# A change to a kernel

A Trainium2 kernel in raw Bass. Each change is traced through the code before it is run; then its result is given, and at the end why.

## The inputs

From the reference program:

~~~python
D_MODEL = 1024
BATCH = 1
SEQ = 256
DEPTH = 2
HEAD_DIM = 64
N_SB_HEADS = 8
N_MOBA_HEADS = 8
N_ATT_HEADS = N_SB_HEADS + N_MOBA_HEADS
ATT_W = N_ATT_HEADS * HEAD_DIM
SB_QBLOCK = 128
MOBA_BLOCK = 256
MOBA_TOPK = 3
MOBA_QBLOCK = 32
N_RET_HEADS = 4
RET_DK = D_MODEL // N_RET_HEADS
RET_DV = 2 * RET_DK
RET_QK_W = N_RET_HEADS * RET_DK
RET_V_W = N_RET_HEADS * RET_DV
RET_CHUNK = 128
D_FF = -(-8 * D_MODEL // 768) * 256
ROPE_THETA = 10000.0
NORM_EPS = 1e-6
GN_EPS = 1e-5
NEG = -1e30
N_EVEN = (DEPTH + 1) // 2
N_ODD = DEPTH // 2
CONV_WIDTH = 512
CONV_GROUPS = 8
CONV_K = 3
MLA_HEADS = 8
MLA_Q_LORA = 256
MLA_KV_LORA = 128
MLA_NOPE = 64
MLA_ROPE = 32
MLA_V = 64
MLA_QK = MLA_NOPE + MLA_ROPE
DIL_PATTERNS = ((128, 1), (512, 4), (2048, 16))
DIL_GROUPS = len(DIL_PATTERNS)
DIL_HEADS = 8
DIL_HEAD_DIM = 64
DIL_WIDTH = DIL_HEADS * DIL_HEAD_DIM
N_BRANCH = 3
Q_BLOCK = 128
EPS = 1e-6
SPLIT_POINTS = tuple(int(v) for v in np.cumsum(SPLIT_SIZES)[:-1])
def setup_inputs(seed=0):
    out = dict(first_inputs(seed))
    for name, value in second_inputs(seed + 1).items():
        if name != "x":
            out[name + "_2"] = value
    return out
def setup_inputs(seed=0):
    import zlib
    import numpy as np
    out = dict(_drawn_inputs(seed))
    spreads = {}
    factors = {'norm_g_2': 2.719,
     'b_gate_2': 2.784,
     'conv_b_2': 6.39,
     'q_a_norm_g_2': 8.0,
     'kv_a_norm_g_2': 8.0,
     'mla_q_norm_g_2': 8.0,
     'mla_k_norm_g_2': 8.0,
     'dil_q_norm_g_2': 8.0,
     'dil_k_norm_g_2': 8.0}
    for name, (base, spread) in spreads.items():
        noise = np.random.default_rng([zlib.crc32(name.encode()), seed]).standard_normal(out[name].shape)
        drawn = base * np.exp(spread * noise) if base else spread * noise
        out[name] = jnp.asarray(drawn.astype(out[name].dtype))
    for name, factor in factors.items():
        out[name] = (out[name] * factor).astype(out[name].dtype)
    return out
~~~

## The kernel

This version passes the check below. Parts that the changes do not touch are left out, as marked.

~~~python
from contextlib import ExitStack
import numpy as np
import concourse.bass as bass
from concourse import mybir
D = 1024
T = 256
P = 128
KT = D // P
HD = 64
D_FF = 2816
FT = D_FF // P
EPS = 1e-6
# ... lines 13 to 24 left out
HYB_BLOCKS = 88 + 12 + 8
# ... lines 26 to 35 left out
HYB_TILES = 88 + 24 + 8
# ... lines 37 to 106 left out
    def wait(self, n=None):
# ... lines 108 to 114 left out
def build(nc, a, out):
# ... lines 116 to 122 left out
    with ctx:
        def sb(name, shape, dt=fp32, stack=ctx):
            return stack.enter_context(nc.sbuf_tensor(name, shape, dt))
        def sem(name):
            return ctx.enter_context(nc.semaphore(name))
# ... lines 128 to 146 left out
        G = ctx.enter_context(nc.psum_tensor("G", [P, 2, 512], fp32))
        S = ctx.enter_context(nc.psum_tensor("S", [P, 3, 512], fp32))
# ... lines 149 to 227 left out
        over.close()
        sb("gap_yh", [P, 16], stack=second)
        yh = sb("yh", [P, 12, 2 * T], f32r, stack=second)
        u = yh[:, 4:12, :]
        s32 = sb("s32", [P, 32], stack=second)
        second.close()
        wuq = sn[:, :, :].rearrange("p a c -> p (a c)")[:, 0:1536].rearrange("p (k n) -> p k n", k=2)
        kpT = ua[0:32, 2:2 + T]
        ra = hpair
        gain0 = silc[:, 0:8]
        sqf = sn[:, :, :].rearrange("p a c -> p (a c)")[:, 0:KT * T].rearrange("p (k n) -> p k n", k=KT)
        wkv = pt2[:, :, :].rearrange("p a c -> p (a c)")[:, 0:1024]
        mh_stack = ExitStack()
        sb("o_gap", [P, 8], stack=mh_stack)
        for n, t in (("o_dist", [P, 1024]), ("o_bones", [P, P]), ("o_lcs", [P, 2, 2, 16]),
                     ("o_rows", [P, LAYERS2, 2, 96])):
            sb(n, t, stack=mh_stack)
        mh = sb("mh", [P, KT, 2 * T], f32r, stack=mh_stack)
        th = sb("th", [P, 6, T], stack=mh_stack)
        mg = sb("mg", [P, 2, T], stack=mh_stack)
        mh_stack.close()
        sq2 = ExitStack()
        sb("o2_gap", [P, 8], stack=sq2)
        for n, t in (("o2_dist", [P, 1024]), ("o2_bones", [P, P]), ("o2_lcs", [P, 2, 2, 16]),
                     ("o2_rows", [P, LAYERS2, 2, 96]), ("o2_dqk", [P, 24, T]), ("o2_dv", [P, 2, 1536])):
            sb(n, t, stack=sq2)
        qks = sb("qks", [P, 2, 2, 8 * 96], stack=sq2)
        sq2.close()
        w_raw = [sem(f"w_raw{i}") for i in range(4)]
        w_hi, w_lo = sem("w_hi"), sem("w_lo")
        blk_done = sem("blk_done")
        tok_done = sem("tok_done")
        slot_free = [sem(f"slot_free{i}") for i in range(4)]
        sq_ready = sem("sq_ready")
        sq_summed = sem("sq_summed")
        ss_done = sem("ss_done")
        ln_done = sem("ln_done")
        rstd_ready = sem("rstd_ready")
        t_ready = sem("t_ready")
        hi_ready = sem("hi_ready")
        h_ready = sem("h_ready")
        s_done, s_free = sem("s_done"), sem("s_free")
        t_done, t_free = sem("t_done"), sem("t_free")
        o_done, o_free = sem("o_done"), sem("o_free")
        o_hi = sem("o_hi")
        in_c, in_ones = sem("in_c"), sem("in_ones")
        in_x, in_cols, in_const, in_att = sem("in_x"), sem("in_cols"), sem("in_const"), sem("in_att")
        in_ret, in_hyb, in_small = sem("in_ret"), sem("in_hyb"), sem("in_small")
        ada_first = [sem(f"ada_first{i}") for i in range(8)]
        ada_raw = [sem(f"ada_raw{i}") for i in range(ADA_SLOTS)]
        ada_done = sem("ada_done")
        rows_done, rows_copied = sem("rows_done"), sem("rows_copied")
        cols_done, vec_ready, gain_done = sem("cols_done"), sem("vec_ready"), sem("gain_done")
        silu_col = sem("silu_col")
        silu_c = sem("silu_c")
        cs_wide, cs_copied = sem("cs_wide"), sem("cs_copied")
        rope_ready = sem("rope_ready")
        sb_ln, sb_sp, sb_a = sem("sb_ln"), sem("sb_sp"), sem("sb_a")
        p_ready, pn_ready = sem("p_ready"), sem("pn_ready")
        ah_hi, ah_ready = sem("ah_hi"), sem("ah_ready")
        r_sc, r_pt, r_o, r_of = sem("r_sc"), sem("r_pt"), sem("r_o"), sem("r_of")
        r_sq, r_added, r_norm, r_y, r_hi, r_lo = (sem(n) for n in ("r_sq", "r_added", "r_norm", "r_y", "r_hi", "r_lo"))
        rv_mean, rv_ready = sem("rv_mean"), sem("rv_ready")
        c_ready, cn_ready = sem("c_ready"), sem("cn_ready")
        qk_in, qk_sq, qk_ss, qk_rs, qk_ready = (sem(n) for n in ("qk_in", "qk_sq", "qk_ss", "qk_rs", "qk_ready"))
        d_sq, d_rs, d_norm = sem("d_sq"), sem("d_rs"), sem("d_norm")
        mj_ready = sem("mj_ready")
        bias_ready = sem("bias_ready")
        weights_ready = sem("weights_ready")
        tanh_ready = sem("tanh_ready")
        a_ready = sem("a_ready")
        y_hi, y_lo = sem("y_hi"), sem("y_lo")
        half_done = sem("half_done")
        m_ready, m_hi, m_lo = sem("m_ready"), sem("m_hi"), sem("m_lo")
        lcol_ready = sem("lcol_ready")
        gain0_ready = sem("gain0_ready")
        u_hi, u_lo = sem("u_hi"), sem("u_lo")
        sqf_ready, sqf_summed = sem("sqf_ready"), sem("sqf_summed")
        ra_ready, mf_ready, mf_root = sem("ra_ready"), sem("mf_ready"), sem("mf_root")
        cs_scaled, csq_ready, z_ready = sem("cs_scaled"), sem("csq_ready"), sem("z_ready")
        dve_own, act_own, pool_own = sem("dve_own"), sem("act_own"), sem("pool_own")
        stored = sem("stored")
        def gslot(g):
            return G[:, g % 2, 0:T]
        def entry_gain(l, k):
            c = C_HYB + LC + L_NORM + k
            return cols[:, c:c + 1] if l else gain0[:, k:k + 1]
        def first_tile(b):
            return gslot(b) if b < 2 else S[:, b - 2, 0:T]
        def att_out(p):
            return O[:, 0:T] if p < 5 else S[:, p - 5, 0:T]
        def taken(g, r4=0):
            return g // 4 + 1 + r4
        block = ctx.enter_context(nc.Block())
        @block.sync
        def _(sp_):
            sp_.dma_start(silc[:, 0:8], a["c"]).then_inc(in_c, 16)
            sp_.dma_start(cs[0:1, :], a["crow"]).then_inc(in_c, 16)
            sp_.dma_start(ones[:, :], a["ones"]).then_inc(in_ones, 16)
            sp_.dma_start(x[:, :, :], a["x"]).then_inc(in_x, 16)
            sp_.dma_start(cols[:, :], a["cols"]).then_inc(in_cols, 16)
            for q in range(8):
                if q == 4:
                    for n in range(4):
                        sp_.dma_start(raw[:, n, :], a["w"][n]).then_inc(w_raw[n], 16)
                sp_.dma_start(adaw[:, 2 * q:2 * q + 2, :], a["ada"][2 * q:2 * q + 2].rearrange("r p c -> p r c"))\
                   .then_inc(ada_first[q], 16)
            for dst, name in ((usum, "usum"), (sbm, "sbm"), (mcos, "mcos"), (msin, "msin")):
                sp_.dma_start(dst[:, :], a[name]).then_inc(in_att, 16)
            for dst, name in ((ident, "ident"), (cmask, "cmask"), (slopes, "slopes")):
                sp_.dma_start(dst[:, :], a[name]).then_inc(in_const, 16)
            with sp_.Fori(1, N_BLOCKS // 4) as t:
                for s in range(4):
                    sp_.wait_ge(w_lo, t * 4 - 3 + s)
                    sp_.dma_start(raw[:, s, :], a["w"][t * 4 + s]).then_inc(w_raw[s], 16)
            for m in range(1, KT, 2):
                for g in (G_END - KT + m - 1, G_END - KT + m):
                    sp_.wait_ge(slot_free[g % 4], taken(g))
                sp_.dma_start(out[:, m - 1:m + 1, :], x[:, m - 1:m + 1, :]).then_inc(stored, 16)
            sp_.wait_ge(stored, 16 * KT // 2)
        @block.gpsimd
        def _(pool):
            pool.wait_ge(ada_first[7], 16)
            for r in range(ADA_LATER):
                if r >= ADA_SLOTS:
                    pool.wait_ge(ada_done, r - ADA_SLOTS + 1)
                pool.dma_start(aw[:, r % ADA_SLOTS, :], a["ada"][16 + r]).then_inc(ada_raw[r % ADA_SLOTS], 16)
            pool.wait_ge(t_ready, 33)
            pool.dma_start(bones[:, :], a["bones"]).then_inc(in_hyb, 16)
            pool.dma_start(dist[:, :], a["dist"]).then_inc(in_hyb, 16)
            pool.dma_start(lcs[:, :, :, :], a["lcs"]).then_inc(in_hyb, 16)
            pool.dma_start(rows[:, :, :, :], a["rows"]).then_inc(in_hyb, 16)
            pool.wait_ge(in_hyb, 64)
            with pool.Fori(0, LAYERS2) as l:
                for j in range(24):
                    head, grp = j // 3, ORDER[j % 3]
                    k = j - 3
                    pool.wait_ge(s_free, L1_S + l * HYB_S + (score_uses(8 + k // 3) - 2 + k % 3 if j >= 3 else 0))
                    c = 8 * grp + head
                    w = DIST[grp].stop - DIST[grp].start
                    pool.tensor_tensor(bias[:, DIST[grp]], dist[:, DIST[grp]], slopes[:, c:c + 1].broadcast_to([P, w]),
                                       ALU.mult).then_inc(bias_ready, 1)
        @block.tensor
        def _(pe):
            def run(b, g, n_out, k_of, moving, b4=0, g4=0, each_k=None, half=None):
                t = 0
                for m in range(n_out):
                    if g + m >= 2:
                        pe.wait_ge(slot_free[(g + m - 2) % 4], taken(g + m - 2) + g4)
                    o = gslot(g + m)
                    for k in range(k_of):
                        c = t % 8
                        slot = (b + t // 8) % 4
                        if c == 0:
                            pe.wait_ge(w_lo, b + t // 8 + 1 + 4 * b4)
                        if each_k is not None and m == 0:
                            each_k(k)
                        mv = moving(m, k)
                        wh, wl = whi[:, slot, c * P:(c + 1) * P], wlo[:, slot, c * P:(c + 1) * P]
                        pe.matmul(o, wh, mv[:, 0:T], start=(k == 0), stop=False)
                        pe.matmul(o, wh, mv[:, T:2 * T], start=False, stop=False)
                        ins = pe.matmul(o, wl, mv[:, 0:T], start=False, stop=(k == k_of - 1))
                        t += 1
                        if t % 8 == 0:
                            ins.then_inc(blk_done, 1)
                        elif half is not None and k == k_of - 1:
                            ins.then_inc(half, 1)
                assert t % 8 == 0
            def run_late(b, g, k_of, early, moving, each_k, b4=0, g4=0):
                ended, told = set(), 0
                for m, ks in ((0, range(early)), (1, range(early)), (0, range(early, k_of)), (1, range(early, k_of))):
                    o = gslot(g + m)
                    if ks[0] == 0:
                        pe.wait_ge(slot_free[(g + m - 2) % 4], taken(g + m - 2) + g4)
                    for k in ks:
                        n, c = (m * k_of + k) // 8, k % 8
                        slot = (b + n) % 4
                        if c == 0:
                            pe.wait_ge(w_lo, b + n + 1 + 4 * b4)
                        if m == 0:
                            each_k(k)
                        mv = moving(m, k)
                        wh, wl = whi[:, slot, c * P:(c + 1) * P], wlo[:, slot, c * P:(c + 1) * P]
                        pe.matmul(o, wh, mv[:, 0:T], start=(k == 0), stop=False)
                        pe.matmul(o, wh, mv[:, T:2 * T], start=False, stop=False)
                        ins = pe.matmul(o, wl, mv[:, 0:T], start=False, stop=(k == k_of - 1))
                        if c == 7:
                            ended.add(n)
                            new = 0
                            while told in ended:
                                told, new = told + 1, new + 1
                            if new:
                                ins.then_inc(blk_done, new)
                n = 2 * k_of // 8
                run(b + n, g + 2, 6, k_of, moving, b4=b4, g4=g4)
            def run_tokens(b, g, j, b4=0, g4=0, by_parity=False):
                for jj, tt in {0: ((0, 0), (0, 1)), 1: ((1, 0), (1, 1)), 2: ((2, 0),), 3: ((3, 0), (2, 1), (3, 1))}[j]:
                    slot = (b + jj) % 4
                    o = G[:, (g + tt) % 2, :]
                    if jj == 0:
                        pe.wait_ge(slot_free[(g + tt - 2) % 4], taken(g + tt - 2) + g4)
                        pe.wait_ge(slot_free[(g + tt) % 4], taken(g + tt - 4) + g4)
                    if tt == 0:
                        pe.wait_ge(w_lo, b + jj + 1 + 4 * b4)
                    for kk in range(2):
                        k = 2 * jj + kk
                        if by_parity:
                            hh, hl = even_odd(h[:, k, 0:T])[:, tt, :], even_odd(h[:, k, T:2 * T])[:, tt, :]
                        else:
                            hh, hl = h[:, k, tt * P:(tt + 1) * P], h[:, k, T + tt * P:T + (tt + 1) * P]
                        wh, wl = whi[:, slot, kk * 512:(kk + 1) * 512], wlo[:, slot, kk * 512:(kk + 1) * 512]
                        pe.matmul(o, hh, wh, start=(k == 0), stop=False)
                        pe.matmul(o, hl, wh, start=False, stop=False)
                        ins = pe.matmul(o, hh, wl, start=False, stop=(k == KT - 1))
                    if tt == 1:
                        ins.then_inc(blk_done, 1)
                    elif jj == 3:
                        ins.then_inc(tok_done, 1)
            def run_two(b, g, base, b4=0, g4=0, src=None, ready=None):
                src = h if src is None else src
                hi_, lo_ = (hi_ready, h_ready) if ready is None else ready
                o = [gslot(g), gslot(g + 1)]
                for n in range(2):
                    pe.wait_ge(slot_free[(g + n - 2) % 4], taken(g + n - 2) + g4)
                pe.wait_ge(w_lo, b + 2 + 4 * b4)
                for k in range(KT):
                    pe.wait_ge(hi_, base + k + 1)
                    for n in range(2):
                        slot = (b + n) % 4
                        for w in (whi, wlo):
                            pe.matmul(o[n], w[:, slot, k * P:(k + 1) * P], src[:, k, 0:T], start=(k == 0 and w is whi),
                                      stop=False)
                for n in range(2):
                    for k in range(KT):
                        if n == 0:
                            pe.wait_ge(lo_, base + k + 1)
                        ins = pe.matmul(o[n], whi[:, (b + n) % 4, k * P:(k + 1) * P], src[:, k, T:2 * T], start=False,
                                        stop=(k == KT - 1))
                    ins.then_inc(blk_done, 1)
            def run_first(tiles):
                for k, n in tiles:
                    if n == 0:
                        pe.wait_ge(hi_ready, k + 1)
                        pe.wait_ge(h_ready, k + 1)
                    if k == 0:
                        pe.wait_ge(w_lo, n + 1)
                    o = first_tile(n)
                    wh, wl = whi[:, n, k * P:(k + 1) * P], wlo[:, n, k * P:(k + 1) * P]
                    pe.matmul(o, wh, h[:, k, 0:T], start=(k == 0), stop=False)
                    pe.matmul(o, wh, h[:, k, T:2 * T], start=False, stop=False)
                    ins = pe.matmul(o, wl, h[:, k, 0:T], start=False, stop=(k == KT - 1))
                    if k == KT - 1:
                        ins.then_inc(blk_done, 1)
            def keep_busy(n, bank):
                for _ in range(n):
                    pe.matmul(bank[:, 0:P], ones[:, :], ones[:, :], start=True, stop=True)
            def sum_squares(base, k):
                pe.wait_ge(sq_ready, base + k + 1)
                ins = pe.matmul(S[:, 2, 0:T], ones[:, :], sq[:, k, :], start=(k == 0), stop=(k == KT - 1))
                if k == KT - 1:
                    ins.then_inc(ss_done, 1)
            def sum_of_squares(n):
                pe.wait_ge(sq_summed, n)
                pe.matmul(S[:, 2, 0:T], ones[:, :], sq[:, 0, :], start=True, stop=False)
                keep_busy(2, S[:, 0, :])
                pe.wait_ge(sq_ready, 8 * n + KT)
                pe.matmul(S[:, 2, 0:T], ones[:, :], sq[:, KT - 1, :], start=False, stop=True).then_inc(ss_done, 1)
                keep_busy(8, S[:, 0, :])
            def ada_rows(half, vec):
                if half:
                    pe.wait_ge(rows_copied, vec + 1)
                for kk in range(2):
                    q = 4 * half + 2 * vec + kk
                    pe.wait_ge(ada_first[q], 16)
                    for j in range(4):
                        ins = pe.matmul(Tp[32 * j:32 * j + 32, vec, :], silcb[:, 4 * kk + j, :],
                                        adaw[:, 2 * q + j // 2, 512 * (j % 2):512 * (j % 2) + 512],
                                        start=(kk == 0), stop=(kk == 1))
                ins.then_inc(rows_done, 1)
            def ada_cols(half, vec):
                pe.wait_ge(rows_copied, 2 * half + vec + 1)
                if half:
                    pe.wait_ge(vec_ready, vec + 1)
                elif vec:
                    pe.wait_ge(ln_done, 1)
                to = S[:, 2, :] if vec else O
                for m in range(4):
                    ins = pe.matmul(to[:, m:m + 1], adrow[:, vec, m * P:(m + 1) * P], ones[:, 0:1], start=True, stop=True)
                ins.then_inc(cols_done, 1)
            def of_h(m, k):
                return h[:, k, :]
            s_ring, t_ring, o_ring = Ring(3), Ring(2), Ring(1)
            def use_s():
                slot, freed, _ = s_ring.next()
                if not (isinstance(freed, int) and freed == 0):
                    pe.wait_ge(s_free, freed)
                return slot
            def use_t():
                slot, freed, _ = t_ring.next()
                if not (isinstance(freed, int) and freed == 0):
                    pe.wait_ge(t_free, freed)
                return slot
            def pv_head(odd, parts, ready, bank=None):
                to = O if bank is None else bank
                if not odd and bank is None:
                    _, freed, _ = o_ring.next()
                    if not (isinstance(freed, int) and freed == 0):
                        pe.wait_ge(o_free, freed)
                pe.wait_ge(*ready)
                o = 64 * odd
                for n, (v0, v1, p_) in enumerate(parts):
                    pe.matmul(to[o:o + 64, 0:T], v0, p_[:, 0:T], start=(n == 0), stop=False)
                    ins = pe.matmul(to[o:o + 64, P:T], v1, p_[:, T:384], start=False,
                                    stop=(n == len(parts) - 1))
                if odd:
                    ins.then_inc(o_done, 1)
            def transposes_p(src):
                slot = use_t()
                for j in range(3):
                    ins = pe.transpose(Tp[:, slot, j * P:(j + 1) * P], src[:, j * P:(j + 1) * P], ident[:, :])
                ins.then_inc(t_done, 1)
            pe.wait_ge(in_ones, 16)
            keep_busy(12, S[:, 0, :])
            for k in range(KT):
                sum_squares(0, k)
            pe.wait_ge(silu_c, 1)
            keep_busy(2, S[:, 0, :])
            ada_rows(0, 0)
            for n in range(2):
                ins = pe.matmul(G[:, n, :], ones[0:1, :], cs[0:1, 512 * n:512 * n + 512], start=True, stop=True)
            ins.then_inc(cs_wide, 1)
            ada_cols(0, 0)
            keep_busy(2, S[:, 0, :])
            ada_rows(0, 1)
            keep_busy(2, S[:, 0, :])
            ada_cols(0, 1)
            keep_busy(8, S[:, 0, :])
            pe.wait_ge(cs_copied, 1)
            for n in range(2):
                run_first([(k, n) for k in range(4)])
            ada_rows(1, 0)
            run_first([(k, 2) for k in range(4)])
            ada_cols(1, 0)
            ada_rows(1, 1)
            run_first([(k, 3) for k in range(4)])
            ada_cols(1, 1)
            keep_busy(6, Tp[:, 0, :])
            for n in (0, 2):
                run_first([(k, n + e) for k in range(4, KT) for e in range(2)])
            def sb_scores(hh):
                g = 13 + 2 * (hh // 2)
                pe.wait_ge(slot_free[g % 4], taken(g))
# ... lines 580 to 590 left out
            def sb_pair(p):
                if p == 0:
                    for g in range(20, 24):
                        pe.wait_ge(slot_free[g % 4], taken(g))
# ... lines 595 to 610 left out
            for b in range(24):
# ... lines 612 to 626 left out
                if i == 1:
                    for g in range(8, 12):
                        pe.wait_ge(slot_free[g % 4], taken(g))
# ... lines 630 to 643 left out
            def ffn(b, g, n):
                run_two(b, g, 8 * n)
                run(b + 2, g + 2, 2, 8, of_h)
                with pe.Fori(1, FT // 2) as i:
                    run(b, g, 4, 8, of_h, b4=i, g4=i)
# ... lines 649 to 664 left out
            def ret_out(hh):
                pe.wait_ge(r_pt, hh + 1)
                pe.wait_ge(rv_ready, hh + 1)
                if hh == 0:
                    for g in range(G_RET + 28, G_RET + 32):
                        pe.wait_ge(slot_free[g % 4], taken(g))
# ... lines 671 to 701 left out
            for l in range(LAYERS2):
                b4, g4 = l * (HYB_BLOCKS // 4), l * (HYB_TILES // 4)
# ... lines 704 to 720 left out
                def block1(j):
                    run(B_HYB + j, G_HYB + j, 1, 8, of_h, b4=b4, g4=g4)
                def block_u(j):
                    run(B_HYB + j, G_HYB + j, 1, 8, lambda m, k: u[:, k, :], b4=b4, g4=g4)
# ... lines 725 to 735 left out
                run_two(B_HYB, G_HYB, l * 8, b4, g4, u, (u_hi, u_lo))
# ... lines 737 to 780 left out
                for j in range(24):
                    if j == 0:
                        run(B_HYB + H_DQ, G_HYB + H_DQ, 1, 8, of_h, b4=b4, g4=g4,
# ... lines 784 to 798 left out
                for j in range(12):
                    run_tokens(B_HYB + H_DV + j // 4 * 4, G_HYB + H_DV + j // 4 * 4, j % 4, b4, g4, by_parity=True)
# ... lines 801 to 848 left out
                for i in range(17):
                    if i == 0:
                        block1(BESIDE[0][0])
                        for g in range(G_HYB + H_CZ - 4, G_HYB + H_CZ):
                            pe.wait_ge(slot_free[g % 4], taken(g) + g4)
# ... lines 854 to 871 left out
                for mm in range(4):
                    for r in range(3):
                        bb, n = B_HYB + H_MERGE + 9 * mm + 3 * r, G_HYB + H_MERGE + 12 * mm + 4 * r
                        run(bb, n, 1, 8, of_h, b4=b4, g4=g4)
                        if mm == 0 and r == 0:
                            pair_outs(7)
                        run(bb + 1, n + 1, 1, 8, of_h, b4=b4, g4=g4)
                        if mm == 0 and r == 0:
                            pe.wait_ge(y_lo, l * 12 + 12)
                        run(bb + 2, n + 2, 2, 4, lambda m, k: yh[:, 4 * ((2 * r + m) % 3) + k, :], b4=b4, g4=g4,
                            half=half_done)
                run_late(B_HYB + H_WO, G_HYB + HYB_TILES - 8, 8, 6, lambda m, k: mh[:, k, :],
                         lambda k: pe.wait_ge(m_lo, l * 8 + k + 1), b4, g4)
        @block.scalar
        def _(act):
# ... lines 887 to 913 left out
            def evac_tokens(g, dst, tt, sums=None):
                for half in range(2):
                    n = 2 * half + tt
                    act.activation(dst[:, tt, half * T:half * T + T], G[:, (g + n) % 2, half * T:half * T + T], ACT.Copy,
                                   accum_out=None if sums is None else sums[:, tt, half:half + 1])\
                       .then_inc(slot_free[(g + n) % 4], 1)
# ... lines 920 to 930 left out
            for half in range(2):
                for vec in range(2):
# ... lines 933 to 936 left out
                    if half == 0 and vec == 0:
                        act.wait_ge(cs_wide, 1)
                        act.activation(cs[:, 0:512], G[:, 0, :], ACT.Copy)
                        act.activation(cs[:, 512:1024], G[:, 1, :], ACT.Copy).then_inc(cs_copied, 1)
# ... lines 941 to 966 left out
            def qkv_tile(b):
# ... lines 968 to 981 left out
                act.activation(dst, first_tile(b) if b < 4 else gslot(b), ACT.Copy, scale=scale)\
                   .then_inc(slot_free[b % 4], 1)
# ... lines 984 to 1003 left out
            def x_squares(b, n_blocks, g, ends, last=False):
                for bb in range(n_blocks):
                    if bb == 2:
                        act.preload_act_table_set(LNEXP)
                    for m in range(8):
                        if ends[m] == bb:
                            if m < 7 and not last:
                                hi(b + bb + 4)
                            act.wait_ge(slot_free[(g + m) % 4], taken(g + m))
# ... lines 1013 to 1020 left out
            def ffn(b, g):
                with act.Fori(0, FT // 2) as i:
                    for q in range(2):
                        gg = g + 2 * q
                        act.wait_ge(blk_done, b + 2 * q + 1 + 4 * i)
                        act.activation(sg[:, q, :], gslot(gg), ACT.Silu).then_inc(slot_free[gg % 4], 1)
                        hi(b + 2 * q + 4, i)
                        hi(b + 2 * q + 5, i)
                        act.wait_ge(slot_free[(gg + 1) % 4], taken(gg + 1) + i)
# ... lines 1030 to 1060 left out
            for b in range(48):
# ... lines 1062 to 1066 left out
                if b < 16:
                    act.activation(rqk[:, b, :], gslot(g), ACT.Copy, scale=1.0 if b < 8 else 256 ** -0.5)\
                       .then_inc(slot_free[g % 4], 1)
# ... lines 1070 to 1072 left out
                else:
                    act.activation(rg[:, b - 32, :], gslot(g), ACT.Silu).then_inc(slot_free[g % 4], 1)
# ... lines 1075 to 1082 left out
            def entry_tile(l, m, g, r4):
                act.wait_ge(slot_free[g % 4], taken(g) + r4)
# ... lines 1085 to 1100 left out
            for l in range(LAYERS2):
                b4, g4 = l * (HYB_BLOCKS // 4), l * (HYB_TILES // 4)
# ... lines 1103 to 1113 left out
                def freed(ins, j):
                    ins.then_inc(slot_free[(G_HYB + j) % 4], 1)
# ... lines 1116 to 1271 left out
                for m in range(8):
                    if l == 0 and m < 7 or l and m < 4:
                        hi(B_HYB + H_WO + m + 4, b4)
                    if l == 0:
                        entry_tile(1, m, G_HYB + HYB_TILES - 8 + m, g4)
# ... lines 1277 to 1280 left out
        def _(dve):
# ... lines 1282 to 1348 left out
            def rope_moba(n):
# ... lines 1350 to 1352 left out
                for s in range(4):
                    dve.wait_ge(slot_free[s], 1 + n)
# ... lines 1355 to 1420 left out
            def x_update(b, n_blocks, g, ends, gate, scale=None, last=False, later=()):
# ... lines 1422 to 1432 left out
                for bb in range(n_blocks):
                    for m in range(8):
                        if ends[m] == bb:
# ... lines 1436 to 1438 left out
                            dve.scalar_tensor_tensor(out=x[:, m, :], in0=gslot(g + m),
                                                     scalar=mod[:, 8 * gate + m:8 * gate + m + 1], in1=x[:, m, :],
                                                     op0=ALU.mult, op1=ALU.add).then_inc(slot_free[(g + m) % 4], 1)
# ... lines 1442 to 1451 left out
            def ffn(b, g, later=()):
                for i in range(FT // 2):
                    for q in range(2):
# ... lines 1455 to 1457 left out
                        dve.wait_ge(slot_free[gg % 4], taken(gg) + i)
                        dve.tensor_tensor(af[:, q, :], gslot(gg + 1), sg[:, q, :],
                                          ALU.mult).then_inc(slot_free[(gg + 1) % 4], 1)
# ... lines 1461 to 1471 left out
            def rope_ret(n):
                A, B = rqk[:, 8 * n:8 * n + 8:2, :], rqk[:, 8 * n + 1:8 * n + 8:2, :]
                cos, sin = bc(rcos[:, :], 4), bc(rsin[:, :], 4)
                for g in range(G_RET + 8 * n + 4, G_RET + 8 * n + 8):
                    dve.wait_ge(slot_free[g % 4], taken(g))
# ... lines 1477 to 1503 left out
            def centre(hh):
                for g in range(G_RET + 16 + 4 * hh, G_RET + 20 + 4 * hh):
                    dve.wait_ge(slot_free[g % 4], taken(g))
# ... lines 1507 to 1556 left out
            for bb in range(FT):
                if bb in of_down:
                    m = of_down.index(bb)
                    dve.wait_ge(blk_done, B_DOWN1 + bb + 1)
                    dve.scalar_tensor_tensor(out=x[:, m, :], in0=gslot(G_DOWN1 + m), scalar=mod[:, 88 + m:89 + m],
                                             in1=x[:, m, :], op0=ALU.mult,
                                             op1=ALU.add).then_inc(slot_free[(G_DOWN1 + m) % 4], 1)
                    dve.wait_ge(slot_free[(G_DOWN1 + m) % 4], taken(G_DOWN1 + m))
# ... lines 1565 to 1568 left out
            for l in range(LAYERS2):
                b4, g4 = l * (HYB_BLOCKS // 4), l * (HYB_TILES // 4)
# ... lines 1571 to 1576 left out
                def freed(ins, n):
                    ins.then_inc(slot_free[(G_HYB + n) % 4], 1)
# ... lines 1579 to 1615 left out
                for k in range(4):
                    n = G_HYB + k
                    dve.wait_ge(slot_free[n % 4], taken(n) + g4)
# ... lines 1619 to 1630 left out
                def z_scale(n):
                    g = G_HYB + 4 + n
                    dve.wait_ge(slot_free[g % 4], taken(g) + g4)
# ... lines 1634 to 1756 left out
                def head_block(j):
# ... lines 1758 to 1765 left out
                    if kind == 1:
                        done(j)
                        dve.wait_ge(slot_free[(n - 1) % 4], taken(n - 1) + g4)
                        freed(dve.tensor_tensor(ua[:, 2:2 + T], gslot(n), at[:, 0, :], ALU.mult), j)
                        dve.wait_ge(slot_free[n % 4], taken(n) + g4)
# ... lines 1771 to 1779 left out
                    if kind == 3:
# ... lines 1781 to 1783 left out
                        dve.wait_ge(slot_free[n % 4], taken(n) + g4)
# ... lines 1785 to 1812 left out
                for mm in range(4):
                    for q in range(6):
# ... lines 1815 to 1824 left out
                        dve.wait_ge(slot_free[gate % 4], taken(gate) + g4)
# ... lines 1826 to 1828 left out
                        else:
                            freed(dve.scalar_tensor_tensor(out=th[:, q, :], in0=th[:, q, :], scalar=1.0, in1=gslot(n),
                                                           op0=ALU.add, op1=ALU.mult), n - G_HYB)
                            dve.wait_ge(slot_free[n % 4], taken(n) + g4)
# ... lines 1833 to 1844 left out
                for m in range(8):
# ... lines 1846 to 1848 left out
                    if l == 0:
                        dve.wait_ge(slot_free[(G_HYB + n) % 4], taken(G_HYB + n) + g4)
# ... lines 1851 to 1875 left out
        return (np.arange(T, dtype=f)[:, None] * inv[None, :]).astype(f)
# ... lines 1877 to 1965 left out
~~~

## The check

Each version is built for the chip and then run in the instruction-level simulator with its race detector on. The run must end, and the outputs must be finite and agree with the reference within bounds. A version can fail by a data race, a semaphore race, a deadlock, NaN or inf, wrong values, a read of memory that it has not written, or a refusal by the build. The simulator fills memory that was never written with NaN and refuses most reads of bytes that still belong to an earlier tile.

## Change 1, to the kernel above

~~~diff
--- before.py
+++ after.py
@@ -308,7 +308,7 @@
         dve_own, act_own, pool_own = sem("dve_own"), sem("act_own"), sem("pool_own")
         stored = sem("stored")
         def gslot(g):
-            return G[:, g % 2, 0:T]
+            return G[:, g % 2, g // 2 % 2 * T:g // 2 % 2 * T + T]
         def entry_gain(l, k):
             c = C_HYB + LC + L_NORM + k
             return cols[:, c:c + 1] if l else gain0[:, k:k + 1]
@@ -372,8 +372,8 @@
             def run(b, g, n_out, k_of, moving, b4=0, g4=0, each_k=None, half=None):
                 t = 0
                 for m in range(n_out):
-                    if g + m >= 2:
-                        pe.wait_ge(slot_free[(g + m - 2) % 4], taken(g + m - 2) + g4)
+                    if g + m >= 4:
+                        pe.wait_ge(slot_free[(g + m) % 4], taken(g + m - 4) + g4)
                     o = gslot(g + m)
                     for k in range(k_of):
                         c = t % 8
@@ -398,7 +398,7 @@
                 for m, ks in ((0, range(early)), (1, range(early)), (0, range(early, k_of)), (1, range(early, k_of))):
                     o = gslot(g + m)
                     if ks[0] == 0:
-                        pe.wait_ge(slot_free[(g + m - 2) % 4], taken(g + m - 2) + g4)
+                        pe.wait_ge(slot_free[(g + m) % 4], taken(g + m - 4) + g4)
                     for k in ks:
                         n, c = (m * k_of + k) // 8, k % 8
                         slot = (b + n) % 4
@@ -448,7 +448,7 @@
                 hi_, lo_ = (hi_ready, h_ready) if ready is None else ready
                 o = [gslot(g), gslot(g + 1)]
                 for n in range(2):
-                    pe.wait_ge(slot_free[(g + n - 2) % 4], taken(g + n - 2) + g4)
+                    pe.wait_ge(slot_free[(g + n) % 4], taken(g + n - 4) + g4)
                 pe.wait_ge(w_lo, b + 2 + 4 * b4)
                 for k in range(KT):
                     pe.wait_ge(hi_, base + k + 1)
~~~

### Trace

1. Hunks in order.
- `gslot(g)`: from `G[:, g % 2, 0:T]` to columns `g // 2 % 2 * T` onward. Bank stays `g % 2`; tiles 0, 1, 2, 3 become bank 0 low, bank 1 low, bank 0 high, bank 1 high.
- `run`: the wait moves from tile g+m-2 to tile g+m-4, on `slot_free[(g + m) % 4]`, and starts at tile 4.
- `run_late`: the same move for its two interleaved tiles.
- `run_two`: the same move for both tiles. `run_tokens` is untouched.

2. Shapes. `G` is [P, 2, 512] fp32, so each `G[:, n, :]` is 2048 bytes per partition, one PSUM bank. T = 256 fp32 is 1024 bytes, so the two halves are 0:256 and 256:512. No access leaves the bank and no matmul crosses one. The operands are legal and no space is added.

3. Do distance-4 waits protect the bytes? Tile 4 maps to bank 0 low, as tile 0 does, and waits `slot_free[0] >= taken(0) = 1`. Tile 6 maps to bank 0 high and waits `slot_free[2] >= 1`, which tile 2 gives (tile 2 lives in `S`). Tile 8 waits `slot_free[0] >= 2`, which is tile 4. In a loop trip, g4 raises both sides equally. Each tile waits for the last holder of its own half, so the bytes are covered.

4. Can a wait be met by the wrong increment? Tile g cannot be released before it is written, and its write waits for tile g-4 on the same semaphore. Increments on one `slot_free` therefore stay serial across ACT and DVE. The lowest threshold is taken(0) = 1, and a weaker wait adds no cycle. No hang appears here.

5. Does `start=True` spoil a neighbouring half? The Trainium skill's PSUM page says that the first matmul clears the written bits of the whole bank on its quadrants, but not the data. In `run`, tile g finishes (`stop=(k == k_of - 1)`) before g+1 starts, and g+2 comes later still. `run_late` and `run_two` interleave only tiles g and g+1, which are in different banks. Groups in one bank are never open together, so finished sums keep their values.

6. `run_tokens` writes `G[:, (g + tt) % 2, :]`, both halves. It waits for tile g+tt-2 and also for `taken(g + tt - 4)`, so both halves are free. `evac_tokens` releases n = 2*half+tt, with bank (g+n)%2 and half n//2. For a g divisible by 4, a following tile g+4 overwrites only the low half of bank 0 after tile g is freed. The bytes fit, yet ACT may still be reading the high half as n = 2.

7. That raises the bank question. The same page says that PSUM must be guarded by bank and quadrant rather than address: a TensorE write and a ScalarE or VectorE read of disjoint columns of one bank collide. M is 128 here, so all quadrants are involved. What orders the write of tile g+2 after the read of tile g?

8. Take `ffn`. ACT waits `blk_done >= b + 1`, then runs `act.activation(sg[:, q, :], gslot(gg), ACT.Silu)`, reading tile g in its bank. PE goes on to g+1 in the other bank, then starts g+2 in the first. Its slot wait is now for g-2. Its other wait is `pe.wait_ge(w_lo, b + t // 8 + 1 + 4 * b4)`, block b+2. After Silu q=0 ACT issues `hi(b + 2 * q + 4, i)` and block b+5, so the weight chain ties tile g's read only to block b+4 and later. Block b+2 was prepared earlier. Nothing printed orders the pair.

9. A middle trip, i = 5, is the same with 20 added to each block and 5 to each slot count: g+2 waits only for its own previous holder. DVE's read of `gslot(gg + 1)` against PE's write of g+3 is equally loose. The last trip has the same two pairs.

10. The earliest instance is in the QKV blocks. Tile 4 is read by ACT through `gslot(b)` in bank 0 low; tile 6 is written to bank 0 high after `slot_free[2] >= 1`, already given by tile 2. The waits in `qkv_tile` and the PE's block loop are partly left out, so this instance stays likely rather than proved; step 8 does not need it.

11. Does timing hide it? One tile is 24 matmuls of 256 columns, longer than a short ACT read, so actual overlap would be rare. That is a duration, not an ordering; a detector working on ordering would report the pair whatever the durations.

12. Weighing: byte ownership, counts and accumulation bits all hold. The fault is the lost bank exclusion between tiles g and g+2, present on every ordinary run through `gslot`. The forecast is a PSUM bank conflict reported as a data race, before any value is compared. The remaining doubt is whether the checker looks at banks by ordering or only at overlap in time.

Verdict before the run: it fails with a data race (chance of passing: 13 in 100).

### Result

The version failed with a data race.

~~~text
PsumBankConflict: PSUM bank conflict (core 0): PE WRITE(G) and the earlier Activation READ(G) both use PSUM bank 0, partitions 0-31, and nothing orders them: the earlier instruction is Activation instruction #40 and engine PE is only synchronized with Activation instructions through #37.
Prior Instruction I-11182 : ACT Activation wait:S[blk_done]>=5 out=[dt.float32@mqk_set+1024:[[2048, 128], [1, 256]]] in=[dt.float32@G_set:[[1024, 128], [1, 256]], 0, 1, 0] func=ActivationFunctionType.Copy  update:S[slot_free0]++1
Current Instruction I-689 :  PE Matmult wait:S[w_lo]>=7 out=[dt.float32@G_set+256:[[1024, 128], [1, 256]]] in=[dt.float32r@h_set:[[4096, 128], [1, 256]], dt.float32r@whi_set+2048:[[4096, 128], [1, 128]]] start_tensor_calc=True stop_tensor_calc=False tile_size=(128, 128) tile_position=(0, 0) 
~~~

## Why change 1 failed

Another version passed the same check. Against the failing version:

~~~diff
--- before.py
+++ after.py
@@ -308,7 +308,7 @@
         dve_own, act_own, pool_own = sem("dve_own"), sem("act_own"), sem("pool_own")
         stored = sem("stored")
         def gslot(g):
-            return G[:, g % 2, g // 2 % 2 * T:g // 2 % 2 * T + T]
+            return G[:, g % 2, 0:T]
         def entry_gain(l, k):
             c = C_HYB + LC + L_NORM + k
             return cols[:, c:c + 1] if l else gain0[:, k:k + 1]
@@ -372,8 +372,8 @@
             def run(b, g, n_out, k_of, moving, b4=0, g4=0, each_k=None, half=None):
                 t = 0
                 for m in range(n_out):
-                    if g + m >= 4:
-                        pe.wait_ge(slot_free[(g + m) % 4], taken(g + m - 4) + g4)
+                    if g + m >= 2:
+                        pe.wait_ge(slot_free[(g + m - 2) % 4], taken(g + m - 2) + g4)
                     o = gslot(g + m)
                     for k in range(k_of):
                         c = t % 8
@@ -398,7 +398,7 @@
                 for m, ks in ((0, range(early)), (1, range(early)), (0, range(early, k_of)), (1, range(early, k_of))):
                     o = gslot(g + m)
                     if ks[0] == 0:
-                        pe.wait_ge(slot_free[(g + m) % 4], taken(g + m - 4) + g4)
+                        pe.wait_ge(slot_free[(g + m - 2) % 4], taken(g + m - 2) + g4)
                     for k in ks:
                         n, c = (m * k_of + k) // 8, k % 8
                         slot = (b + n) % 4
@@ -448,7 +448,7 @@
                 hi_, lo_ = (hi_ready, h_ready) if ready is None else ready
                 o = [gslot(g), gslot(g + 1)]
                 for n in range(2):
-                    pe.wait_ge(slot_free[(g + n) % 4], taken(g + n - 4) + g4)
+                    pe.wait_ge(slot_free[(g + n - 2) % 4], taken(g + n - 2) + g4)
                 pe.wait_ge(w_lo, b + 2 + 4 * b4)
                 for k in range(KT):
                     pe.wait_ge(hi_, base + k + 1)
@@ -489,10 +489,8 @@
             def sum_of_squares(n):
                 pe.wait_ge(sq_summed, n)
                 pe.matmul(S[:, 2, 0:T], ones[:, :], sq[:, 0, :], start=True, stop=False)
-                keep_busy(2, S[:, 0, :])
                 pe.wait_ge(sq_ready, 8 * n + KT)
                 pe.matmul(S[:, 2, 0:T], ones[:, :], sq[:, KT - 1, :], start=False, stop=True).then_inc(ss_done, 1)
-                keep_busy(8, S[:, 0, :])
             def ada_rows(half, vec):
                 if half:
                     pe.wait_ge(rows_copied, vec + 1)
~~~

The named pair is tile 4 read, tile 6 write. ACT's copy waits `blk_done` >= 5, reads `G` from offset 0 (bank 0, low half) and raises `slot_free0`. The matmul waits `w_lo` >= 7, which is block 6, and writes `G_set+256`, the high half of the same bank. In `run`, tile 6 now waits `slot_free[(g + m) % 4]` >= `taken(g + m - 4)`, so `slot_free[2]` >= 1, the release of tile 2. Tile 2 lives in `S`, so for this pair the wait guards nothing in `G`; the high half's previous bytes, the `cs_wide` product, are covered by the PE's wait on `cs_copied`. Neither wait guards the bank against the read of tile 4. Block 6's weights do not bring the order either: PE knows Activation only through #37, and the reader is #40.

The deciding rule stands in the Trainium skill's PSUM page and in the message: two engines must be ordered per bank and quadrant, even at disjoint columns.

The passing version waits `slot_free[(g + m - 2) % 4]` >= `taken(g + m - 2)`. For tile 6 that is `slot_free[0]` >= 2, raised for the second time by that very copy. `run_late` and `run_two` get the same wait back, and `gslot` returns to one low half per bank, which distance 2 protects. This cures the fault. The passing version also drops both `keep_busy` calls from `sum_of_squares`; they write only `S`, so they are no part of the reported pair in `G`.

A chip is exposed too: by that page it does not arbitrate, raises `PSUM_COLLISION` and spoils data when the accesses overlap in time. Whether they would overlap here was not run.

The trace in hindsight. The forecast was right. Step 7 decided it, by asking for order per bank after step 3 had closed the bytes. Step 10 named the exact pair that the message prints, tiles 4 and 6, and rightly kept it at likely because `qkv_tile` and the block loop are partly left out; the result settles it. The checker doubt in step 12 is settled as well: the message argues from synchronization, with no overlap in time. One sentence of step 3 is too broad: "Each tile waits for the last holder of its own half" does not hold for tiles 6 and 7, since tiles 2 and 3 live in `S` and the high halves of `G` were last held by the `cs_wide` product; `cs_copied` covers those bytes, so the step's conclusion stands. The rarity of overlap in step 11 is a guess from durations. Steps 8 and 9, and "present on every ordinary run through `gslot`" in step 12, were not run and depend partly on left-out lines; the waits of PE on four slots at a time may order some pairs.

To carry over. When a change packs two live tiles into one PSUM bank and loosens the reuse wait to the holder of the same half, check that each TensorE write still waits for the other engine's last read anywhere in that bank and quadrant.
